# A change to a kernel

A Trainium2 kernel in raw Bass. Each change is traced through the code before it is run; then its result is given, and at the end why.

## The inputs

From the reference program:

~~~python
D_MODEL = 2048
BATCH = 1
SEQ = 256
DEPTH = 1
HEAD_DIM = 128
N_MIX_HEADS = D_MODEL // HEAD_DIM
A_HEADS = N_MIX_HEADS // 4
B_HEADS = (N_MIX_HEADS - A_HEADS) // 2
C_HEADS = N_MIX_HEADS - A_HEADS - B_HEADS
A_DK = HEAD_DIM
A_DV = HEAD_DIM
A_W = A_HEADS * A_DK
B_W = B_HEADS * HEAD_DIM
C_W = C_HEADS * HEAD_DIM
MIX_W = A_W + B_W + C_W
IN_SPLITS = [A_W, A_W, A_W, A_W, B_W, B_W, B_W, B_HEADS, C_W, C_W, C_W]
IN_COLS = sum(IN_SPLITS)
A_CHUNK = 64
B_Q_BLOCK = 128
C_BLOCK = 256
C_TOPK = 3
C_Q_BLOCK = 64
D_FF = 5632
CONV_W = 3
PLE_DIM = 256
EPS = 1e-6
TINY = 1e-30
NEG = -1e30
MIX_WIDTH = D_MODEL
BLOCK = 128
SWA_HEADS = 16
SWA_KV_HEADS = 2
SWA_HEAD_DIM = 64
SWA_GROUP = SWA_HEADS // SWA_KV_HEADS
WINDOW = 128
REL_BUCKETS = 32
REL_MAX_DIST = 128
MLA_HEADS = 8
MLA_Q_RANK = 384
MLA_KV_RANK = 128
MLA_NOPE_DIM = 128
MLA_ROPE_DIM = 64
MLA_V_DIM = 128
MLA_QK_DIM = MLA_NOPE_DIM + MLA_ROPE_DIM
ROPE_THETA = 10000.0
D_FF_2 = 4 * D_MODEL
OFF_SWA_Q = 0
def setup_inputs(seed=0):
    out = dict(first_inputs(seed))
    for name, value in second_inputs(seed + 1).items():
        if name != "x":
            out[name + "_2"] = value
    return out
def setup_inputs(seed=0):
    import zlib
    import numpy as np
    out = dict(_drawn_inputs(seed))
    spreads = {}
    factors = {'attn_norm': 3.946,
     'fox_bf': 4.395,
     'hgrn_onorm': 8.0,
     'fox_qnorm': 8.0,
     'fox_knorm': 8.0,
     'moba_qnorm': 8.0,
     'moba_knorm': 8.0,
     'ffn_norm': 4.233,
     'conv_b': 8.0,
     'ple_norm': 64.0,
     'b_mod_2': 5.096,
     'attn_norm_g_2': 8.0,
     'swa_sinks_2': 200.0,
     'rel_bias_2': 12.301,
     'mla_q_norm_g_2': 31.587,
     'mla_kv_norm_g_2': 38.469,
     'mlp_norm_g_2': 22.836,
     'final_norm_g_2': 21.845}
    for name, (base, spread) in spreads.items():
        noise = np.random.default_rng([zlib.crc32(name.encode()), seed]).standard_normal(out[name].shape)
        drawn = base * np.exp(spread * noise) if base else spread * noise
        out[name] = __import__('jax').numpy.asarray(drawn.astype(out[name].dtype))
    for name, factor in factors.items():
        out[name] = (out[name] * factor).astype(out[name].dtype)
    return out
~~~

## The kernel

This version passes the check below. Parts that the changes do not touch are left out, as marked.

~~~python
from contextlib import ExitStack
import numpy as np
import concourse.bass as bass
from concourse import mybir
F32 = mybir.dt.float32
F32R = mybir.dt.float32r
ACT = mybir.ActivationFunctionType
ALU = mybir.AluOpType
AX = mybir.AxisListType
P = 128
T = 256
DM = 2048
KB = DM // P
EPS = 1e-6
TINY = 1e-30
NEG = -1e30
HD = 128
A_H, B_H, C_H = 4, 6, 6
D_FF = 5632
D_FF2 = 8192
SWA_H, SWA_D, SWA_KV = 16, 64, 2
MLA_H, MLA_N, MLA_R = 8, 128, 64
MLA_QR, MLA_KVR = 384, 128
# ... lines 24 to 31 left out
U_A, U_B, U_C = 16, 19, 18
# ... lines 33 to 35 left out
U_IN2 = 15
# ... lines 37 to 39 left out
UNITS = U_A + U_B + U_C + 2 * U_OUT + U_FFN1 + U_PLEP + U_PLEG + U_IN2 + U_UQ + U_UKV + 2 * U_OUT + U_FFN2
RAW = 4
HS = 4
LOOK = 3
NMOD = 2 * 6 * KB
MOD_SLOTS = 2
COLS = {}
# ... lines 47 to 53 stand in the diff
def stages(*names):
    return {n: i + 1 for i, n in enumerate(names)}
class Counts:
    def __init__(self, eng, **start):
        self.eng, self.n, self.i, self.per = eng, dict(start), None, {}
    def val(self, name, value):
        step = self.per.get(name, 0)
        return value + self.i * step if step else value
    def loop(self, times, body, **per):
        before = dict(self.n)
# ... lines 64 to 85 left out
def build(nc, a):
    ctx = ExitStack()
    with ctx:
        base = [16512]
        def at(name, shape, off_kb, dt=F32):
            return nc.alloc_sbuf_tensor_at(name, shape, dt, offset=base[0] + int(off_kb * 1024))
# ... lines 92 to 108 left out
        sec = at("sec", [P, 37, T], 144)
# ... lines 110 to 114 left out
        S0, S1 = 0, 19
        ident = at("ident", [P, P], 181)
        ones = at("ones", [P, P], 181.5)
        dist = at("dist", [P, T], 182)
        causal = at("causal", [P, T], 183)
        par = at("par", [P, NPAR], 184)
# ... lines 121 to 123 left out
        small = at("small", [P, 64], 187.125)
        stat = lambda J, n: small[:, 8 * (J % 3) + 2 * n:8 * (J % 3) + 2 * n + 2]
        fqt = small[:, 24:24 + 2 * B_H]
        gsc = at("gsc", [P, 2], 187.375)
        T0 = 187.5
# ... lines 129 to 138 left out
        kq = at("kq", [P, A_H, T], T0 + 4)
        atd = at("atd", [P, 2, 512], T0 + 8)
        at01 = at("at01", [P, 512], T0 + 12)
        vtok = at("vtok", [P, 2, 512], T0 + 14)
        hmask = at("hmask", [P, 8, P], 128 + 8)
        prob = at("prob", [P, 3, 3 * P], T0)
        probT = at("probT", [P, 2, 3 * P], T0 + 4.5)
        vt = at("vt", [P, 2 * P], T0 + 9)
# ... lines 147 to 154 stand in the diff
        hsqh = at("hsqh", [P, 2, 512], T0 + 10, F32R)
        hrs = at("hrs", [P, T], T0 + 4)
        hpair = at("hpair", [P, T], T0 + 5, F32R)
        strip = at("strip", [P, 2 * B_H - 1 + P], T0 + 19, F32R)
        apair = at("apair", [P, T], T0 + 1, F32R)
        pick = at("pick", [P, 2 * B_H], T0 + 19.625, F32R)
# ... lines 161 to 189 left out
        PS = [ctx.enter_context(nc.psum_tensor(f"ps{i}", [P, 512], F32)) for i in range(8)]
# ... lines 191 to 194 left out
        s_round, s_split, s_used, s_evac = map(sem, ("hi_rounded", "lo_ready", "half_used", "block_taken"))
        s_modl = [sem(f"mod_loaded{i}") for i in range(MOD_SLOTS)]
        s_modu, s_mod = sem("mod_used"), sem("mod_ready")
        s_dch = sem("dve_chain")
# ... lines 199 to 207 left out
        s_pick, s_fT, s_fq = sem("selectors_ready"), sem("gate_sums_transposed"), sem("gate_sums_by_query")
# ... lines 209 to 214 left out
        s_hsq, s_hss, s_hrms, s_hr, s_hb, s_hn, s_qk = map(sem, (
# ... lines 216 to 220 left out
        s_vT, s_vt, s_fa, s_fv = map(sem, ("v_transposed", "v_tokens", "gate_act", "gate_dve"))
# ... lines 222 to 234 left out
        cols = lambda name: par[:, COLS[name][0]:COLS[name][0] + COLS[name][1]]
# ... lines 236 to 238 left out
        FIRST = {}
# ... lines 240 to 265 left out
            if kind == "quad":
                return [(2 * h + b, [(4 * b + k, k) for k in range(4)], True, True) for b in range(2)]
            raise ValueError(kind)
        NBLK = {"full": 1, "eight": 2, "quad": 4}
        XPAIR = [xs[:, k, :, :] for k in range(KB)]
        XFFN = XPAIR[0:8] + [xc[:, k, :, :] for k in range(8)]
# ... lines 272 to 281 stand in the diff
        SCALED["ffn2"] = SCALED["in2"] + U_IN2
        hpairs = lambda buf, n=CH: [buf[:, j, :, :] for j in range(n)]
        EARLY_SUMS = 2
        FIRST_BLOCKS, ENTRY_SUMS = 4, {5: (0, 1), 6: (2,), 7: (3,)}
        MOD_UNIT = 5
        JOB_LAG = 3
        LEVELS = LVL + [128]
        FOX_V, FOX_J, MOBA_N = 7, 13, 2 * U_C - 9
# ... lines 290 to 302 left out
        LATE_MODS = 18
# ... lines 304 to 307 left out
        swa_steps = lambda i: [s for s, at_half in enumerate(SWA_STEP) if at_half == i]
        mla_steps = lambda i: share(MLA_H + JOB_LAG, i, MLA_J, 2 * U_OUT - 1)
        out_taken = lambda steps, i: [j - JOB_LAG for j in steps(i) if j >= JOB_LAG]
        qt = lambda t: slice(t * P, (t + 1) * P)
        into = lambda j: strip[:, 2 * B_H - 1 - j:2 * B_H - 1 - j + P]
        spread = lambda j: pick[:, j:j + 1].to_broadcast([P, P])
        low_rows = lambda n: slice(32, 32 + n)
        acc_cols = lambda t, first, n: acc[t][first // 1024][:, first % 1024:first % 1024 + n]
# ... lines 316 to 327 stand in the diff
                                          (spread(h), fkey[:, 0:keys(t)])],
                        bias=causal, scale=1.0, slope=None, sink=None, row=lambda t: fqt[:, B_H * t + h:B_H * t + h + 1],
                        v=[vfox[:, q, h * P:(h + 1) * P] for q in range(2)], rows=slice(0, P), out=mix[:, A_H + h, :])
        def moba_job(h):
            return dict(scores=lambda t: [(sec[:, S1 + h, qt(t)], sec[:, S1 + C_H + h, 0:keys(t)])],
                        bias=dist, scale=None, slope=SLOPES[h], sink=None,
                        v=[vmoba[:, q, h * P:(h + 1) * P] for q in range(2)], rows=slice(0, P), out=mix[:, A_H + B_H + h, :])
# ... lines 335 to 363 left out
        def _(sp):
            def load_x(g):
                sp.dma_start(x[:, 4 * g:4 * g + 4, :], a["x"][:, 4 * g:4 * g + 4, :]).then_inc(s_x[g], 16)
            sp.dma_start(par[:, :], a["par"]).then_inc(s_par, 16)
# ... lines 368 to 380 left out
            rounds, rest = divmod(UNITS - RAW, RAW)
# ... lines 382 to 398 left out
        def _(pool):
# ... lines 400 to 424 left out
            pool.wait_ge(s_used, 2 * FIRST["in2"][0])
# ... lines 426 to 438 left out
            pool.wait_ge(s_used, 2 * (FIRST["ffn2"][0] + 2 * CH))
            pool.dma_start(finrow[:, :], row(a["fin"])).then_inc(s_finr, 16)
        @block.tensor
        def _(pe):
            c, low_next = Counts(pe, h=0, b=0, hp=0), [False]
            def high_run(kind, src, half, hh, b, opens):
                hi = wh[:, hh % HS, :]
# ... lines 446 to 476 left out
            def unit(kind, src, xwait=None, between=None, joined=False, split=False, paired=False, turn=True):
# ... lines 478 to 481 left out
                for half in range(2):
# ... lines 483 to 486 left out
                    hi, lo = wh[:, hh % HS, :], wl[:, hh % HS, :]
                    for bi, tiles, first, last in gemm_blocks(kind, half):
# ... lines 489 to 491 left out
                        for n, (t, k) in enumerate(tiles):
                            if xwait is not None and (half == 0 or kind == "full"):
# ... lines 494 to 511 left out
                        if not joined and not split:
                            pe.wait_ge(s_split, c.val("h", hh + 1))
                            for n, (t, k) in enumerate(tiles):
                                m = nc.tensor.matmul(out[:, 0:T], lo[:, t * P:(t + 1) * P], src[k][:, 0, :], start=False,
                                                     stop=last and n == len(tiles) - 1, skip_group_check=True)
                    m.then_inc(s_used, 1)
                    c.n["h"] += 1
# ... lines 519 to 525 stand in the diff
                    pe.wait_ge(s_split, hh + 1)
# ... lines 527 to 539 stand in the diff
                    m.then_inc(s_used, 1)
                    c.n["h"] += 1
                if e == of - 1:
                    c.n["b"] += TOK_BANKS[width]
            def square_sums(n, i=0):
                pe.wait_ge(s_sqs, SUMS(n) + i + 1)
                nc.tensor.matmul(PS[4][:, 0:T], ones[:, :], summed_to(n, i), start=i == 0, stop=i == (0 if n else 3)).then_inc(s_ssq, 1)
            def head_norm(m, i):
# ... lines 548 to 556 left out
                if 6 <= i < 9:
                    pe.wait_ge(s_hr, m + 1)
                    for j in (2 * i - 12, 2 * i - 11):
                        if j >= 4:
                            pe.wait_ge(s_hn, 6 * m + j - 3)
# ... lines 562 to 594 left out
            def level(lv):
                pe.wait_ge(s_hv, HV[f"kq{lv}"] if lv else HV["silu_q"])
                for t in range(2 if lv < 128 else 1):
                    for h in range(A_H):
                        ks = (kq if lv else kk)[:, h, qt(t)]
# ... lines 600 to 602 left out
            def hgrn(i):
# ... lines 604 to 612 left out
                if i == H_END + 1:
                    pe.wait_ge(s_ha, HA["at01"])
                    pe.wait_ge(s_evac, FIRST["B"][1])
# ... lines 616 to 633 left out
            def first_blocks():
                for h in range(2 * FIRST_BLOCKS):
# ... lines 636 to 638 left out
                    hi, lo = wh[:, h % HS, :], wl[:, h % HS, :]
# ... lines 640 to 642 left out
                    for g in range(2):
                        low = []
                        for k in range(4 * g, 4 * g + 4):
# ... lines 646 to 648 left out
                            last = q == 1 and k == 7
# ... lines 650 to 670 left out
            def projection(u, between):
                if u in TOK:
                    token_unit(u, between)
                else:
                    unit("full", XPAIR, between=between, split=u in SPLIT_COLS)
            for u in range(FIRST_BLOCKS, U_A + U_B):
# ... lines 677 to 691 stand in the diff
                projection(U_A + U_B + u, lambda q: fox(2 * u + q))
            def moba(i):
                for j in moba_steps(i):
                    if j == JOB_LAG:
                        pe.wait_ge(s_evac, FIRST["out"][1])
                    if j == 0:
                        pe.wait_ge(s_hn, 12)
# ... lines 699 to 705 left out
            def down(buf, between=lambda i: None, last=False):
                c.n["hp"] += CH
                pe.wait_ge(s_h, c.n["hp"])
                for g in range(4):
# ... lines 710 to 713 left out
                    for i, (e, ts) in enumerate([(e, (t,)) for t in range(2) for e in range(4)] if apart else
# ... lines 715 to 719 left out
                        for n in range(2):
                            k = 2 * e + n
                            hi, lo = (w[:, hh % HS, 512 * n:512 * (n + 1)] for w in (wh, wl))
# ... lines 723 to 741 left out
            def sums_back(m):
                pe.wait_ge(s_evac, FIRST["ffn1"][1] + 2 * CH * NC1 + CH * (NC1 - 1) + CH_LAST + 2 * (m // 2 + 1))
# ... lines 744 to 766 left out
            for _ in range(2 * U_PLEP):
                hh, b = c.n["h"], c.n["b"]
                pe.wait_ge(s_split, hh + 1)
                for q in range(2):
                    pe.wait_ge(s_evac, b + q - 3)
                    for r in range(2):
                        out = PS[(b + q) % 4][:, r * T:(r + 1) * T]
                        for k in range(2):
                            w = slice((4 * q + 2 * r + k) * P, (4 * q + 2 * r + k + 1) * P)
                            hi, lo = wh[:, hh % HS, w], wl[:, hh % HS, w]
# ... lines 777 to 795 left out
            def swa(i):
                if i == 4:
                    square_sums(N_ATTN2)
                if i == VT_AT:
                    pe.wait_ge(s_rr, 1)
                    pe.wait_ge(s_evac, FIRST["in2"][1] + SWA_V + 1)
# ... lines 802 to 804 left out
                if i == LAT + 1:
# ... lines 806 to 810 left out
                    nc.tensor.matmul(PS[7][:, T:2 * T], ones[:, :], hsq4[:, 3, :], start=True, stop=True).then_inc(s_hss, 1)
# ... lines 812 to 823 left out
            for n in range(2 * (U_UQ + U_UKV)):
# ... lines 825 to 845 left out
                for q in range(nb):
                    pe.wait_ge(s_evac, b + q - 3)
                    if n in VALUE_HALF:
                        out, xh, xl = PS[(b + q) % 4], src[0][:, 0, qt(q)], src[0][:, 1, qt(q)]
                        hi, lo = wh[:, hh % HS, 0:512], wl[:, hh % HS, 0:512]
# ... lines 851 to 854 left out
                    for r in range(2):
                        out = PS[(b + q) % 4][:, r * T:(r + 1) * T]
                        for k, pair in enumerate(src):
                            t = (2 * q + r) * len(src) + k
                            hi, lo = wh[:, hh % HS, t * P:(t + 1) * P], wl[:, hh % HS, t * P:(t + 1) * P]
# ... lines 860 to 884 left out
        def _(act):
# ... lines 886 to 914 left out
            def half_copy(tmps):
                u = c.n["u"]
                c.n["u"] += 1
                if u in TOK:
                    width, e, of = TOK[u][2:]
# ... lines 920 to 956 left out
            def root(n):
                act.wait_ge(s_ssq, SUMS(n + 1))
                nc.scalar.activation(RSTD[n][:, 0:T], PS[4][:, 0:T], ACT.Sqrt, scale=1.0 / DM, bias=col("eps")).then_inc(s_rms, 1)
# ... lines 960 to 972 left out
            def his(phase, dsts, srcs):
                act.wait_ge(s_used, 2 * FIRST[phase][0])
                for d, s in zip(dsts, srcs):
                    nc.scalar.activation(d[:, 0, :], s, ACT.Copy).then_inc(s_yh, 1)
            def add_bias(phase, j, dst, fn=ACT.Identity):
                act.wait_ge(s_scl, SCALED[phase] + j + 1)
                nc.scalar.activation(dst, tb[:, j % 2, 0:T], fn, bias=tb[:, j % 2, T:T + 1]).then_inc(s_evac, 1)
            def head_norm(m, s0, i):
# ... lines 981 to 987 left out
                if i == 4:
                    act.wait_ge(s_hss, 6 * m + 6)
                    nc.scalar.activation(hrs[:, :], PS[6][:, 0:T], ACT.Sqrt, scale=1.0 / HD, bias=col("eps")).then_inc(s_hrms, 1)
            def job_step(j0, make, n, j):
                if 0 <= j - 3 < n:
                    d, J = make(j - 3), j0 + j - 3
                    act.wait_ge(s_pv, J + 1)
                    nc.scalar.activation(d["out"], PS[7][d["rows"], 0:T], ACT.Copy).then_inc(s_oe, 1)
                if 0 <= j - 2 < n:
# ... lines 997 to 1000 left out
                    nc.scalar.activation(probT[:, J % 2, :], PS[6][:, 0:3 * P], ACT.Copy).then_inc(s_pt, 1)
# ... lines 1002 to 1022 left out
            def entry(i):
# ... lines 1024 to 1027 left out
                if i == 2:
                    act.wait_ge(s_c, 16)
                    nc.scalar.activation(cexp[:, :], crow[:, :], ACT.Exp, scale=-1.0).then_inc(s_cact, 1)
# ... lines 1031 to 1035 left out
            def hgrn(i):
                k, r = divmod(i - H_LV, H_STEP)
                if i == H_EXP:
                    act.wait_ge(s_scl, A_H)
                    nc.scalar.activation(kq[:, :, :], f4, ACT.Exp, scale=-1.0).then_inc(s_ha, 1)
                    act.wait_ge(s_hv, HV["lb_d"])
                    nc.scalar.activation(small[:, 20:24], small[:, 16:20], ACT.Exp).then_inc(s_ha, 1)
                if i == H_LN:
                    act.wait_ge(s_hv, HV["ln_in"])
                    nc.scalar.activation(f4, f4, ACT.Ln)
                    nc.scalar.activation(kq[:, :, :], kq[:, :, :], ACT.Ln, scale=1.0 / LN_SPLIT).then_inc(s_ha, 1)
                if i == H_SIGQ:
                    act.wait_ge(s_hv, HV["w_free_q"])
                    act.wait_ge(s_scl, 2 * A_H)
                    nc.scalar.activation(kq[:, :, :], q4, ACT.Sigmoid).then_inc(s_ha, 1)
                if i == H_GATE:
                    act.wait_ge(s_scl, SCALED["B"])
                    nc.scalar.activation(gsig[:, :, :], g4, ACT.Sigmoid).then_inc(s_ha, 1)
                if r == 1 and 0 <= k < len(LEVELS):
                    act.wait_ge(s_hv, HV[f"dec{LEVELS[k]}"])
                    nc.scalar.activation(kq[:, :, :], kq[:, :, :], ACT.Exp).then_inc(s_ha, 1)
                if i == H_END:
                    act.wait_ge(s_hp, HP["lvl128"])
                    nc.scalar.activation(at01[:, :], PS[4][:, :], ACT.Copy).then_inc(s_ha, 1)
# ... lines 1060 to 1065 left out
                if i == H_END + 2:
                    act.wait_ge(s_hp, HP["var"])
                    nc.scalar.activation(kk[:, 0, :], PS[4][:, 0:T], ACT.Sqrt, scale=1.0 / HD, bias=col("eps")).then_inc(s_ha, 1)
# ... lines 1069 to 1074 left out
            for u in range(FIRST_BLOCKS, U_A):
                step(between=lambda q: hgrn(2 * u + q), first=low_half_a)
            for u in range(U_A, U_A + U_B):
                step(between=lambda q: hgrn(2 * u + q), first=low_half_a)
            def fox(i):
                if i == 0:
                    act.wait_ge(s_hv, HV["done"])
# ... lines 1082 to 1101 stand in the diff
                    act.wait_ge(s_scl, SCALED["C"] + 2 * C_H)
                head_norm(1, S1, i - MOBA_N)
                if 0 <= i - MIX_AT < 4:
                    his("C", XMIX["out"][2 * (i - MIX_AT):], [mix[:, 2 * (i - MIX_AT) + k, :] for k in range(2)])
            for u in range(U_C):
                step(between=lambda q: fox(2 * u + q), first=low_half_a)
            def moba(i):
# ... lines 1109 to 1149 left out
            def h_hi(buf, j):
                c.n["y"] += 1
                act.wait_ge(s_hy, c.val("y", c.n["y"]))
                nc.scalar.activation(buf[:, j, 0, :], yf[:, (c.n["y"] - 1) % 2, :], ACT.Copy).then_inc(s_hh, 1)
# ... lines 1154 to 1168 left out
            def hi_p():
                act.wait_ge(s_p, 16)
                for k in range(2):
                    nc.scalar.activation(XP[k][:, 0, :], pin[:, k, :], ACT.Copy).then_inc(s_yh, 1)
# ... lines 1173 to 1187 left out
            def proj_take(n):
                act.wait_ge(s_used, c.n["h"])
                act.wait_ge(s_evac, FIRST["plep"][1] + 2 * n)
                for q in range(2):
                    nc.scalar.activation(mix[:, 4 * n + 2 * q:4 * n + 2 * q + 2, :].rearrange("p a t -> p (a t)"),
                                         PS[(FIRST["plep"][1] + 2 * n + q) % 4][:, :], ACT.Copy).then_inc(s_evac, 1)
# ... lines 1194 to 1212 left out
            def sigmoid(j):
                act.wait_ge(s_scl, SCALED["pleg"] + j + 1)
                nc.scalar.activation(yf[:, j % 2, :], yf[:, j % 2, :], ACT.Sigmoid).then_inc(s_ps, 1)
            c.n["b"] = FIRST["pleg"][1]
            def shifted(j):
                if j == 1:
                    act.wait_ge(s_used, 2 * FIRST["pleg"][0])
# ... lines 1220 to 1245 left out
            def swa(i):
# ... lines 1247 to 1249 left out
                if i == LAT + 1:
                    act.wait_ge(s_hss, 14)
                    for k in range(2):
                        nc.scalar.activation(hvr[:, k, :], PS[7][:, k * T:(k + 1) * T], ACT.Sqrt,
                                             scale=1.0 / (MLA_QR, MLA_KVR)[k], bias=col("eps")).then_inc(s_hrms, 1)
# ... lines 1255 to 1293 left out
            def relu2(n):
# ... lines 1295 to 1298 left out
                act.wait_ge(s_evac, FIRST["ffn2"][1] + n + 1)
# ... lines 1300 to 1305 left out
            def x_by_token(i):
                if i < 8:
                    g, t = divmod(i, 2)
                    act.wait_ge(s_xT, i + 1)
                    nc.scalar.activation(xt[:, t, 512 * g:512 * (g + 1)], PS[4 + i % 4][:, :], ACT.Copy).then_inc(s_xtok, 1)
# ... lines 1311 to 1327 left out
            for t in range(2):
# ... lines 1329 to 1334 left out
                for q in range(2):
                    b = y[:, t, 512 * q:512 * (q + 1)]
                    nc.scalar.activation(b, b, ACT.Copy, scale=rcol[:, t:t + 1]).then_inc(s_fina, 1)
# ... lines 1338 to 1344 left out
        def _(dve):
            c = Counts(dve, h=0, b=0, c=0, m=0, g=0, y=0, l=0, t=0, k=0, a=0)
            def link(*ins):
                for i in ins:
                    i.then_inc(s_dch, 1)
                c.n["c"] += len(ins)
                dve.wait_ge(s_dch, c.val("c", c.n["c"]))
            def sub(h):
                if h < 2 * UNITS:
                    dve.wait_ge(s_round, c.val("h", h + 1))
                    if h // 2 in SPLIT_COLS:
# ... lines 1356 to 1358 left out
                        nc.vector.tensor_tensor(high, full[:, :, o:e], high.bitcast(F32), ALU.subtract).then_inc(s_split, 1)
                        return
                    nc.vector.tensor_tensor(wl[:, h % HS, :], raw[:, (h // 2) % RAW, (h % 2) * 1024:(h % 2 + 1) * 1024],
                                            wh[:, h % HS, :].bitcast(F32), ALU.subtract).then_inc(s_split, 1)
            def half(before=None, after=None, pre=None):
# ... lines 1364 to 1375 left out
            def bank():
                c.n["b"] += 1
                return PS[(c.n["b"] - 1) % 4]
# ... lines 1379 to 1381 left out
            def take_scaled(dst, tmps, by):
# ... lines 1383 to 1385 left out
                nc.vector.tensor_tensor(tmp, bank()[:, 0:T], tmp, ALU.add).then_inc(s_evac, 1)
                dve.wait_ge(s_evac, c.val("b", c.n["b"]))
                nc.vector.tensor_tensor(dst, tmp, by[:, 0:T], ALU.mult).then_inc(s_scl, 1)
                c.n["a"] += 1
                c.n["t"] += 1
            def take_tokens(u):
                tile, at_col, width, e, of = TOK[u]
                if e < of - 1:
                    return
# ... lines 1395 to 1401 stand in the diff
                else:
                    ps = bank()
                    for t in range(2):
                        m = nc.vector.tensor_scalar(tile[:, t, at_col:at_col + T], ps[:, t * T:(t + 1) * T],
                                                    rtok[:, t:t + 1], None, ALU.mult)
                    m.then_inc(s_evac, 1)
            def sum_halves(tmps):
# ... lines 1409 to 1411 left out
                nc.vector.tensor_tensor(tmp, bank()[:, 0:T], tmp, ALU.add).then_inc(s_evac, 1)
                c.n["a"] += 1
            def scale_sum(dst, tmps, by):
                n = c.n["t"]
                dve.wait_ge(s_evac, n + 1)
                nc.vector.tensor_tensor(dst, tmps[:, n % tmps.shape[1], :], by[:, 0:T], ALU.mult).then_inc(s_scl, 1)
# ... lines 1418 to 1421 left out
            def add_joined(ks):
                for k in ks:
                    nc.vector.tensor_tensor(x[:, k, :], bank()[:, 0:T], x[:, k, :], ALU.add).then_inc(s_evac, 1)
# ... lines 1425 to 1440 left out
            def mods(n):
                for j in range(n):
                    m = c.n["m"]
                    dve.wait_ge(s_modl[m % 2], 16 * (m // 2 + 1))
                    nc.vector.tensor_tensor_reduce(out=modraw[:, m % 2, :], in0=modraw[:, m % 2, :],
                                                   in1=cb[:, (m % 2) * 1024:(m % 2 + 1) * 1024],
                                                   scale=1.0, scalar=0.0, op0=ALU.mult, op1=ALU.add,
# ... lines 1448 to 1473 left out
            def lo_x(name, ks):
                for k in ks:
                    dve.wait_ge(s_yh, XS[name] + k + 1)
                    b = XOF[name][k]
                    nc.vector.scalar_tensor_tensor(b[:, 1, 0:T], x[:, k, :], GAIN[name][:, k:k + 1],
                                                   b[:, 0, 0:T].bitcast(F32), ALU.mult, ALU.subtract).then_inc(s_xs, 1)
            def shift_lo(n, shift):
                dve.wait_ge(s_sh, 2 * n + 1)
                nc.vector.tensor_tensor(xd[:, :, 1, T:T + 2], shift.unsqueeze(2).to_broadcast([P, KB, 2]),
                                        xd[:, :, 0, T:T + 2].bitcast(F32), ALU.subtract).then_inc(s_sh, 1)
            def take_rstd(phase, j, by):
                if j >= 2:
                    dve.wait_ge(s_evac, FIRST[phase][1] + j - 1)
                nc.vector.tensor_tensor(tb[:, j % 2, :], bank()[:, 0:T + 2], by[:, :], ALU.mult).then_inc(s_scl, 1)
            def lo(ready, pair, src, shift=None):
                dve.wait_ge(s_yh, ready + 1)
                hi = pair[:, 0, :].bitcast(F32)
# ... lines 1491 to 1495 left out
            def square_adds(n, g):
                pair, other = sq[:, g % 2, 0:2, :], sq[:, 1 - g % 2, 0:2, :]
                dve.wait_ge(s_sq, 4 * n + g + 1)
                nc.vector.tensor_tensor(pair, pair, sq[:, g % 2, 2:4, :], ALU.add).then_inc(s_sqh, 1)
                dve.wait_ge(s_sqh, 4 * n + g + 1)
                if n and g:
                    nc.vector.tensor_tensor(pair, pair, other, ALU.add).then_inc(s_sqr, 1)
                    dve.wait_ge(s_sqr, MERGES(n) + g)
                if not n or g == 3:
                    if n:
                        dve.wait_ge(s_ssq, max(4, SUMS(n - 1)))
                    nc.vector.tensor_tensor(summed_to(n, g), pair[:, 0, :], pair[:, 1, :], ALU.add).then_inc(s_sqs, 1)
# ... lines 1508 to 1520 left out
            def head_norm(m, s0, gq, gk, i):
                if 0 <= i < 3:
                    for j in (2 * i, 2 * i + 1):
                        dve.wait_ge(s_hsq, 6 * m + j + 1)
                        nc.vector.tensor_tensor(hsql[:, j % 2, :], hsq[:, j % 2, :], hsqh[:, j % 2, :].bitcast(F32),
                                                ALU.subtract).then_inc(s_hlow, 1)
# ... lines 1527 to 1550 left out
                            m = nc.vector.scalar_tensor_tensor(prob[:, J % 3, part(t)], s, d["scale"], b, ALU.mult, ALU.add)
# ... lines 1552 to 1560 left out
                        m = nc.vector.tensor_scalar(stat(J, 0), stat(J, 3), d["sink"], -1.0, ALU.max, ALU.mult)
# ... lines 1562 to 1603 left out
            def decays(k):
# ... lines 1605 to 1613 left out
                nc.vector.tensor_tensor(left(kq[:, :, :], lv), end, left(b, lv), ALU.subtract).then_inc(s_hv, 1)
                mask = hmask[:, 0 if prev == 0 else 1 + LVL.index(prev), :].unsqueeze(1).to_broadcast([P, A_H, P])
                for t in range(2):
                    ps = PS[4 + t][:, :].rearrange("p (h s) -> p h s", h=A_H)
# ... lines 1618 to 1628 left out
            def hgrn(i):
                k, r = divmod(i - H_LV, H_STEP)
                if i == H_ROOT + 1:
                    dve.wait_ge(s_rspread, 1)
                    nc.vector.tensor_copy(rtok, PS[5][:, 0:2]).then_inc(s_rtok, 1)
                if i == H_EXP:
                    nc.vector.tensor_tensor(lbd, cols("lb"), cols("lb"), ALU.subtract).then_inc(s_hv, 1)
# ... lines 1636 to 1653 left out
                if i == H_SCAN:
                    dve.wait_ge(s_ha, HA["ln"])
                    nc.vector.tensor_tensor(f4, f4, kq[:, :, :], ALU.add).then_inc(s_hv, 1)
# ... lines 1657 to 1669 left out
                if i == H_PICK:
# ... lines 1671 to 1674 left out
                    for o in (0, 32):
                        rows = slice(o, o + 2 * B_H)
                        nc.vector.tensor_copy(pick[rows, :], ident[rows, rows])
                        nc.vector.tensor_copy(strip[:, 2 * B_H - 1 + o:2 * B_H + o], ones[:, 0:1]).then_inc(s_pick, 1)
# ... lines 1679 to 1717 left out
            fulls(U_A, keep_first, between=lambda i: (entry(i), hgrn(i)), late=3)
            def first_mod(i):
                if i == 2 * MOD_UNIT:
                    dve.wait_ge(s_cb, 16)
            taken_b, taken_c = keep(S0, U_A), keep(S1, U_A + U_B)
            fulls(U_B, lambda j: taken_b(j, j), lambda j: j >= MOD_UNIT, lambda i: (hgrn(2 * U_A + i), first_mod(i)))
# ... lines 1724 to 1748 stand in the diff
                    for k in (2 * (i - MIX_AT) - 2, 2 * (i - MIX_AT) - 1):
                        lo(XS["mix"] + k, XMIX["out"][k], mix[:, k, :])
            def fox_jobs(i):
                for j in fox_steps(i):
                    if j == 0:
                        dve.wait_ge(s_fq, 1)
# ... lines 1755 to 1772 left out
            def conv(j):
# ... lines 1774 to 1777 left out
                nc.vector.scalar_tensor_tensor(cv[:, q, :], hg[:, q, 0:T], w(0), cv[:, q, :], ALU.mult, ALU.add).then_inc(s_conv, 1)
# ... lines 1779 to 1790 left out
            def h_lo(buf, j):
                l = c.n["l"]
                dve.wait_ge(s_hh, c.val("l", l + 1))
                nc.vector.tensor_tensor(buf[:, j, 1, :], yf[:, l % 2, :], buf[:, j, 0, :].bitcast(F32),
                                        ALU.subtract).then_inc(s_h, 1)
# ... lines 1796 to 1841 left out
            def sums_to_x(m):
                dve.wait_ge(s_accT, m + 1)
                b = x[:, 2 * m:2 * m + 2, :].rearrange("p a t -> p (a t)")
                nc.vector.tensor_tensor(b, PS[4 + m % 4][:, :], b, ALU.add).then_inc(s_accx, 1)
# ... lines 1846 to 1864 left out
            dve.wait_ge(s_evac, FIRST["down1"][1])
# ... lines 1866 to 1884 left out
                i = nc.vector.tensor_tensor(m, m, cols("bmod")[:, n0 * KB:n1 * KB], ALU.add)
# ... lines 1886 to 1894 left out
            rest = NMOD - LATE_MODS - c.n["m"]
# ... lines 1896 to 2033 left out
            def sum_step(chunk, g, t):
# ... lines 2035 to 2039 left out
                nc.vector.tensor_tensor(gated[:, n % 2, :], bank()[:, :], g2row[:, cols_g], ALU.mult).then_inc(s_evac, 1)
                dve.wait_ge(s_evac, c.n["b"])
                nc.vector.tensor_tensor(xt[:, t, cols_g], xt[:, t, cols_g], gated[:, n % 2, :], ALU.add).then_inc(s_xa, 1)
# ... lines 2043 to 2056 left out
            def final(i):
# ... lines 2058 to 2060 left out
                if i == 2 * CH - 2:
                    dve.wait_ge(s_lsq, 6)
                    link(nc.vector.tensor_reduce(pre, ssq.rearrange("p (t g) -> p t g", g=4)[:, :, 0:3], AX.X, ALU.add))
                    nc.vector.tensor_scalar(pre, pre, 1.0 / DM, col("eps"), ALU.mult, ALU.add).then_inc(s_pre, 1)
# ... lines 2065 to 2084 left out
def kernel(**inputs):
# ... lines 2086 to 2091 left out
    def tiles(m):
        k, n = m.shape
        return m.reshape(k // P, P, n // P, P).transpose(2, 1, 0, 3)
    w = np.zeros((UNITS, P, 2, 8, P), f32)
    at = [0]
    def put(t, per_half):
        b, _, k, _ = t.shape
        if per_half == 0:
            w[at[0]:at[0] + b] = t.reshape(b, P, 2, 8, P)
            at[0] += b
        else:
            t = t.reshape(b // (2 * per_half), 2, per_half, P, k, P).transpose(0, 3, 1, 2, 4, 5)
            n = t.shape[0]
            w[at[0]:at[0] + n, :, :, 0:per_half * k] = t.reshape(n, P, 2, per_half * k, P)
            at[0] += n
    def put_rows(t):
        t = t.transpose(2, 1, 0, 3)
        for first, nb in ((0, 4), (4, t.shape[2] - 4)):
            if nb:
                ks = 8 // nb
                part = t[:, :, first:first + nb, :].reshape(nb, 2, ks, P, nb * P).transpose(0, 3, 1, 2, 4)
                w[at[0]:at[0] + nb] = part.reshape(nb, P, 2, 8, P)
                at[0] += nb
    def put_by_rows(t):
        t = t.transpose(2, 1, 0, 3)
        for first in range(0, t.shape[2], 4):
# ... lines 2118 to 2121 left out
    def row_halves_apart(n):
        t = w[0:n].transpose(2, 0, 1, 3, 4).copy()
        w[0:n] = t.reshape(n, 2, P, 8, P).transpose(0, 2, 1, 3, 4)
    w_in = i["w_in"][0]
    a_w, b_w, c_w = A_H * HD, B_H * HD, C_H * HD
    o = 4 * a_w + 3 * b_w
    put(tiles(w_in[:, a_w:2 * a_w]), 0)
    row_halves_apart(A_H)
# ... lines 2130 to 2139 stand in the diff
        put(tiles(i["w_out"][0])[:, :, k:k + KB // 2, :], 1)
    gate, up, down = (i[k][0] for k in ("w_gate", "w_up", "w_down"))
    n = CH * P
    for c in range(NC1 + 1):
        put(tiles(gate[:, c * n:(c + 1) * n]), 0)
        if c:
            put_by_rows(tiles(down[(c - 1) * n:c * n, :]))
# ... lines 2147 to 2163 left out
    first = at[0] - U_UQ - U_UKV
# ... lines 2165 to 2178 left out
    par = np.zeros((P, NPAR), f32)
    def param(name, v):
        o, k = COLS[name]
        par[:, o:o + k] = v.reshape(k, P).T
    for name, key in (("attn", "attn_norm"), ("ffn", "ffn_norm"), ("ple", "ple_norm"), ("attn2", "attn_norm_g_2"),
                      ("mlp2", "mlp_norm_g_2"), ("fq", "fox_qnorm"), ("fk", "fox_knorm"),
# ... lines 2185 to 2191 stand in the diff
    par[:, COLS["conv"][0]:] = taps.transpose(2, 1, 0).reshape(P, -1)
    p_, j_ = np.arange(P)[:, None], np.arange(T)[None, :]
    seen = j_ <= P + p_
    dist = np.where(seen, -(P + p_ - j_), -1e33).astype(f32)
    causal = np.where(seen, 0.0, NEG).astype(f32)
    s_, t_ = np.arange(P)[:, None], np.arange(P)[None, :]
    hmask = np.stack([s_ == t_] + [(s_ // (2 * m) == t_ // (2 * m)) & (s_ // m % 2 == 0) & (t_ // m % 2 == 1)
# ... lines 2199 to 2206 left out
    half = MLA_R // 2
# ... lines 2208 to 2233 left out
~~~

## The check

Each version is built for the chip and then run in the instruction-level simulator with its race detector on. The run must end, and the outputs must be finite and agree with the reference within bounds. A version can fail by a data race, a semaphore race, a deadlock, NaN or inf, wrong values, a read of memory that it has not written, or a refusal by the build. The simulator fills memory that was never written with NaN and refuses most reads of bytes that still belong to an earlier tile.

## Change 1, to the kernel above

~~~diff
--- before.py
+++ after.py
@@ -47,7 +47,7 @@
 _n = 0
 for _name, _k in (("attn", 16), ("ffn", 16), ("ple", 16), ("attn2", 16), ("mlp2", 16),
                   ("fq", 1), ("fk", 1), ("mq", 1), ("mk", 1), ("onorm", 1), ("lb", 4),
-                  ("qn", 3), ("kvn", 1), ("bf", 1), ("sink", 16), ("eps", 1), ("bmod", 96), ("conv", 4 * (D_FF // P))):
+                  ("qn", 3), ("kvn", 1), ("bf", 6), ("sink", 16), ("eps", 1), ("bmod", 96), ("conv", 4 * (D_FF // P))):
     COLS[_name] = (_n, _k)
     _n += _k
 NPAR = _n
@@ -147,8 +147,10 @@
         vfox = at("vfox", [P, 2, B_H * HD], 144 + 2 * B_H)
         vmoba = at("vmoba", [P, 2, C_H * HD], 144 + 19 + 2 * C_H)
         rtok = small[:, 40:42]
-        gtmp = at("gtmp", [B_H, T], T0 + 17)
-        fsum = at("fsum", [B_H, T], T0 + 17)
+        upper = at("upper", [P, T], T0 + 17)
+        glog = at("glog", [P, 2, P], T0 + 15)
+        gz = small[:, 42:42 + 2 * B_H]
+        gexp = at("gexp", [P, 2 * B_H], 187.4375)
         fkey = at("fkey", [P, T], T0 + 18, F32R)
         hsq = at("hsq", [P, 2, 512], T0)
         hsql = at("hsql", [P, 2, 512], T0 + 6, F32R)
@@ -272,10 +274,10 @@
         XP = [px[:, k, :, :] for k in range(2)]
         XD = [xd[:, k, :, :] for k in range(KB)]
         XOF = {"attn": XPAIR, "ffn": XFFN, "ple": XPAIR, "attn2": XD, "mlp2": XD}
-        SPLIT_COLS = {U_A + U_B - 1: (32, 64), FIRST["in2"][0] + U_IN2 - 1: (64, P)}
+        SPLIT_COLS = {FIRST["in2"][0] + U_IN2 - 1: (64, P)}
         XLAT = [xlat[:, k, :, :] for k in range(4)]
         XMIX = {"out": [xm[:, k, :, :] for k in range(KB // 2)] + XPAIR[8:16], "out2": XPAIR[8:16] + XPAIR[0:8]}
-        SCALED = {"B": 3 * A_H, "C": 3 * A_H + 2 * B_H + 1}
+        SCALED = {"B": 3 * A_H, "C": 3 * A_H + 2 * B_H}
         SCALED["out"] = SCALED["C"] + 2 * C_H
         SCALED["pleg"] = SCALED["out"] + 2 * (D_FF // P)
         SCALED["in2"] = SCALED["pleg"] + U_PLEG
@@ -316,12 +318,16 @@
         part = lambda t: slice(P * t, P * (2 * t + 1))
         keys = lambda t: P * (t + 1)
         TOK = {}
+        GATED = T + B_H
         for first, n, tile in ((8, A_H, vtok), (U_A + 2 * B_H, B_H, vfox), (U_A + U_B + 2 * C_H, C_H, vmoba)):
             for k in range(4):
                 TOK[first + k] = (tile, 0, 512, k, 4)
-            for k in range(n - 4):
-                TOK[first + 4 + k] = (tile, 512, T, k, 2)
-        TOK_BANKS = {512: 2, T: 1}
+            width, of = (GATED, 3) if tile is vfox else (T, 2)
+            for k in range(of if n > 4 else 0):
+                TOK[first + 4 + k] = (tile, 512, width, k, of)
+        TOK_BANKS = {512: 2, GATED: 2, T: 1}
+        rows_of = lambda width, n: range(*((0, 3, 6, 9, 12, 14, 16)[n:n + 2] if width == GATED else
+                                           (1024 // width * n, 1024 // width * (n + 1))))
         assert all(n in (4, 6) for n in (A_H, B_H, C_H))
         def fox_job(h):
             return dict(scores=lambda t: [(sec[:, S0 + h, qt(t)], sec[:, S0 + B_H + h, 0:keys(t)]),
@@ -519,7 +525,6 @@
                 c.n["b"] += NBLK[kind]
             def token_unit(u, between):
                 tile, at_col, width, e, of = TOK[u]
-                ks = 1024 // width
                 for half in range(2):
                     between(half)
                     hh, b = c.n["h"], c.n["b"]
@@ -527,13 +532,12 @@
                     if e == half == 0:
                         for q in range(TOK_BANKS[width]):
                             pe.wait_ge(s_evac, b + q - 3)
-                    for n in range(ks):
-                        k = ks * (2 * e + half) + n
+                    for n, k in enumerate(rows_of(width, 2 * e + half)):
                         xh, xl = XPAIR[k][:, 0, :], XPAIR[k][:, 1, :]
                         hi, lo = (w[:, hh % HS, n * width:(n + 1) * width] for w in (wh, wl))
                         for t in range(2):
-                            out = PS[(b + t) % 4][:, :] if width == 512 else PS[b % 4][:, t * T:(t + 1) * T]
-                            opens = k == 0 and (width == 512 or t == 0)
+                            out = PS[b % 4][:, t * T:(t + 1) * T] if width == T else PS[(b + t) % 4][:, 0:width]
+                            opens = k == 0 and (width > T or t == 0)
                             nc.tensor.matmul(out, xh[:, qt(t)], hi, start=opens, stop=False, skip_group_check=True)
                             nc.tensor.matmul(out, xh[:, qt(t)], lo, start=False, stop=False, skip_group_check=True)
                             m = nc.tensor.matmul(out, xl[:, qt(t)], hi, start=False, stop=k == KB - 1, skip_group_check=True)
@@ -677,15 +681,20 @@
                 projection(u, lambda q: hgrn(2 * u + q))
             def fox(i):
                 head_norm(0, i - 1)
+                if i == FOX_J - 1:
+                    pe.wait_ge(s_hn, 6)
+                    pe.wait_ge(s_fv, 2)
+                    tri, rest = upper[:, 0:P], upper[:, P:T]
+                    nc.tensor.matmul(PS[7][:, T:2 * T], glog[:, 0, :], upper[:, :], start=True, stop=False)
+                    nc.tensor.matmul(PS[7][:, T + P:2 * T], glog[:, 1, :], tri, start=False, stop=True)
+                    nc.tensor.matmul(PS[7][:, 0:B_H], tri, glog[:, 0, 0:B_H], start=True, stop=True)
+                    nc.tensor.matmul(PS[7][:, B_H:2 * B_H], rest, glog[:, 0, 0:B_H], start=True, stop=False)
+                    nc.tensor.matmul(PS[7][:, B_H:2 * B_H], tri, glog[:, 1, 0:B_H], start=False, stop=True).then_inc(s_fT, 1)
                 for j in fox_steps(i):
                     if j == JOB_LAG:
                         pe.wait_ge(s_evac, FIRST["C"][1] - 1)
                     if j == 0:
-                        pe.wait_ge(s_hn, 6)
                         pe.wait_ge(s_qk, 1)
-                        for t in range(2):
-                            m = nc.tensor.transpose(PS[7][:, B_H * t:B_H * (t + 1)], fsum[:, qt(t)], ident[0:B_H, 0:B_H])
-                        m.then_inc(s_fT, 1)
                     job_step(J_FOX, fox_job, B_H, j)
                 head_norm(1, i - MOBA_N)
             for u in range(U_C):
@@ -1082,20 +1091,18 @@
                     act.wait_ge(s_scl, SCALED["C"])
                 if i != 1:
                     head_norm(0, S0, max(i - 1, 0))
-                if i == FOX_V - 1:
-                    nc.scalar.activation(gtmp[:, :], sec[32:32 + B_H, S0 + 18, :], ACT.Copy).then_inc(s_fa, 1)
-                if i == FOX_V + 1:
+                if i == FOX_V:
+                    act.wait_ge(s_evac, FIRST["C"][1])
+                    nc.scalar.activation(gexp[:, :], gz, ACT.Abs).then_inc(s_fa, 1)
+                    act.wait_ge(s_fa, 1)
+                    nc.scalar.activation(gexp[:, :], gexp[:, :], ACT.Exp, scale=-1.0).then_inc(s_fa, 1)
+                if i == FOX_V + 2:
                     act.wait_ge(s_fv, 1)
-                    nc.scalar.activation(gtmp[:, :], sec[0:B_H, S0 + 18, :], ACT.Abs).then_inc(s_fa, 1)
-                    act.wait_ge(s_fa, 2)
-                    nc.scalar.activation(gtmp[:, :], gtmp[:, :], ACT.Exp, scale=-1.0).then_inc(s_fa, 1)
-                if i == FOX_V + 3:
-                    act.wait_ge(s_fv, 2)
-                    nc.scalar.activation(gtmp[:, :], gtmp[:, :], ACT.Ln).then_inc(s_fa, 1)
+                    nc.scalar.activation(gexp[:, :], gexp[:, :], ACT.Ln).then_inc(s_fa, 1)
+                if i == FOX_J - 1:
+                    act.wait_ge(s_fT, 1)
+                    nc.scalar.activation(fqt, PS[7][:, 0:2 * B_H], ACT.Copy).then_inc(s_fq, 1)
                 for j in fox_steps(i):
-                    if j == 0:
-                        act.wait_ge(s_fT, 1)
-                        nc.scalar.activation(fqt, PS[7][:, 0:2 * B_H], ACT.Copy).then_inc(s_fq, 1)
                     job_step(J_FOX, fox_job, B_H, j)
                 if i == MOBA_N:
                     act.wait_ge(s_oe, J_MOBA)
@@ -1395,7 +1402,13 @@
                 if tile is vtok:
                     dve.wait_ge(s_rtok, 1)
                     dve.wait_ge(s_cw, 16)
-                if width == 512:
+                if width == GATED:
+                    for t in range(2):
+                        ps = bank()
+                        nc.vector.tensor_scalar(tile[:, t, at_col:at_col + T], ps[:, 0:T], rtok[:, t:t + 1], None, ALU.mult)
+                        nc.vector.scalar_tensor_tensor(gz[:, B_H * t:B_H * (t + 1)], ps[:, T:GATED], rtok[:, t:t + 1], cols("bf"),
+                                                       ALU.mult, ALU.add).then_inc(s_evac, 1)
+                elif width == 512:
                     for t in range(2):
                         nc.vector.tensor_scalar(tile[:, t, 0:512], bank()[:, :], rtok[:, t:t + 1], None, ALU.mult
                                                 ).then_inc(s_evac, 1)
@@ -1724,25 +1737,25 @@
             dve.wait_ge(s_const, 48)
             link(nc.vector.tensor_scalar(gsc[:, 0:1], cols("fq"), HD ** -0.5, None, ALU.mult),
                  nc.vector.tensor_scalar(gsc[:, 1:2], cols("mq"), HD ** -0.5, None, ALU.mult))
-            z = sec[0:B_H, S0 + 18, :]
             def fox(i):
                 head_norm(0, S0, gsc[:, 0:1], cols("fk"), i - 1)
-                if i == FOX_V:
-                    dve.wait_ge(s_fa, 1)
-                    nc.vector.scalar_tensor_tensor(z, z, cols("bf")[0:B_H, :], gtmp[:, :], ALU.add, ALU.add).then_inc(s_fv, 1)
-                if i == FOX_V + 2:
+                if i == FOX_V - 1:
+                    link(nc.vector.memset(glog[:, :, :], 0.0), nc.vector.memset(upper[:, P:T], 1.0),
+                         nc.vector.tensor_scalar(upper[:, 0:P], causal[:, P:T], 0.0, None, ALU.is_lt))
+                    link(nc.vector.tensor_tensor(upper[:, 0:P], upper[:, 0:P], ident[:, :], ALU.add))
+                if i == FOX_V + 1:
+                    dve.wait_ge(s_fa, 2)
+                    link(nc.vector.tensor_scalar(gz, gz, 0.0, None, ALU.min))
+                    nc.vector.tensor_scalar(gexp[:, :], gexp[:, :], 1.0, None, ALU.add).then_inc(s_fv, 1)
+                if i == FOX_V + 3:
                     dve.wait_ge(s_fa, 3)
-                    link(nc.vector.tensor_scalar(z, z, 0.0, None, ALU.min))
-                    nc.vector.tensor_scalar(gtmp[:, :], gtmp[:, :], 1.0, None, ALU.add).then_inc(s_fv, 1)
-                if i == FOX_V + 4:
-                    dve.wait_ge(s_fa, 4)
-                    link(nc.vector.tensor_tensor(z, z, gtmp[:, :], ALU.subtract))
-                    link(nc.vector.tensor_tensor_scan(fsum[:, qt(0)], ones[0:B_H, :], z[:, qt(0)], 0.0, ALU.mult, ALU.add))
-                    link(nc.vector.tensor_tensor_scan(fsum[:, qt(1)], ones[0:B_H, :], z[:, qt(1)], fsum[:, P - 1:P],
-                                                      ALU.mult, ALU.add))
-                    hi = fkey[0:B_H, :]
-                    link(nc.vector.tensor_scalar(hi, fsum[:, :], -1.0, None, ALU.mult))
-                    nc.vector.scalar_tensor_tensor(fkey[low_rows(B_H), :], fsum[:, :], -1.0, hi.bitcast(F32),
+                    nc.vector.tensor_tensor(glog[:, :, 0:B_H], gz.rearrange("p (t h) -> p t h", h=B_H),
+                                            gexp[:, :].rearrange("p (t h) -> p t h", h=B_H), ALU.subtract).then_inc(s_fv, 1)
+                if i == FOX_J - 1:
+                    dve.wait_ge(s_fT, 1)
+                    hi, sums = fkey[0:B_H, :], PS[7][0:B_H, T:2 * T]
+                    link(nc.vector.tensor_scalar(hi, sums, -1.0, None, ALU.mult))
+                    nc.vector.scalar_tensor_tensor(fkey[low_rows(B_H), :], sums, -1.0, hi.bitcast(F32),
                                                    ALU.mult, ALU.subtract).then_inc(s_qk, 1)
                 head_norm(1, S1, gsc[:, 1:2], cols("mk"), i - MOBA_N)
                 if 0 < i - MIX_AT <= 4:
@@ -2130,10 +2143,13 @@
     put(tiles(w_in[:, 0:a_w]), 0)
     put_rows(tiles(w_in[:, 2 * a_w:3 * a_w]))
     put(tiles(w_in[:, 3 * a_w:o - b_w]), 0)
-    put_rows(tiles(w_in[:, o - b_w:o]))
-    gate_cols = np.zeros((DM, P), f32)
-    gate_cols[:, 0:B_H] = gate_cols[:, 32:32 + B_H] = w_in[:, o:o + B_H]
-    put(tiles(gate_cols), 0)
+    v_w = w_in[:, o - b_w:o + B_H]
+    put_rows(tiles(v_w[:, 0:4 * HD]))
+    last = v_w[:, 4 * HD:].reshape(KB, P, 2 * HD + B_H)
+    for n, (k0, k1) in enumerate(((0, 3), (3, 6), (6, 9), (9, 12), (12, 14), (14, 16))):
+        rows = last[k0:k1].transpose(1, 0, 2).reshape(P, -1)
+        w[at[0] + n // 2, :, n % 2].reshape(P, 8 * P)[:, 0:rows.shape[1]] = rows
+    at[0] += 3
     put(tiles(w_in[:, o + B_H:o + B_H + 2 * c_w]), 0)
     put_rows(tiles(w_in[:, o + B_H + 2 * c_w:o + B_H + 3 * c_w]))
     for k in (0, KB // 2):
@@ -2185,7 +2201,7 @@
                       ("mq", "moba_qnorm"), ("mk", "moba_knorm"), ("onorm", "hgrn_onorm"), ("lb", "lb_logits"),
                       ("qn", "mla_q_norm_g_2"), ("kvn", "mla_kv_norm_g_2"), ("bmod", "b_mod_2")):
         param(name, i[key])
-    par[0:B_H, COLS["bf"][0]] = i["fox_bf"][0]
+    par[:, COLS["bf"][0]:COLS["bf"][0] + B_H] = i["fox_bf"][0]
     par[:, COLS["eps"][0]] = EPS
     par[:, COLS["sink"][0]:COLS["sink"][0] + SWA_H] = i["swa_sinks_2"].reshape(-1)[order]
     taps = np.concatenate([i["conv_w"][0], i["conv_b"]], axis=0).reshape(4, -1, P)
~~~

### Trace

1. The hunks, in order.
 - `bf` grows from 1 to 6 columns, so NPAR goes from 383 to 388.
 - `gtmp`/`fsum` go. `upper` (T0+17), `glog` (T0+15), `gz` (`small` 42:54) and `gexp` (187.4375) arrive.
 - `SPLIT_COLS` loses the gate unit, and `SCALED["C"]` falls by one.
 - `TOK` gains width 262 over three units and two banks; `rows_of` gives the k ranges.
 - `token_unit` follows `rows_of`.
 - PE `fox` gets five matmuls into PS[7] at i=12, replacing two transposes.
 - ACT `fox` works on `gz`/`gexp`, and its `fqt` copy moves to i=12.
 - `take_tokens` has a GATED branch.
 - DVE `fox` builds `upper`, `glog` and `fkey`.
 - The host packs V and gate columns together and broadcasts `fox_bf`.

2. Unit count and weights. B had 12 + 4 + 2 + 1 = 19 units and now has 12 + 4 + 3 = 19, equal to `U_B`. Halves hold rows 0-2, 3-5, 6-8, 9-11, 12-13, 14-15. The longest is 3 × 262 = 786 columns of 1024. The host fills `w[at[0] + n // 2, :, n % 2]` with the same ranges, and `rows_of(width, 2 * e + half)` walks them identically. Every k from 0 to 15 is met once.

3. Banks. The old tail used one bank for V and one for the gate; the new tail uses two, so the 16 banks of B are kept. `opens` holds at k=0 for each t in its own bank. `if e == half == 0` waits for both banks, and `take_tokens` calls `bank()` twice with one `s_evac` increment each. Output [:, 0:262] is 1048 bytes, inside 2 KiB. The counts of `s_evac` agree. `half_copy` and the `FIRST` computation are partly unseen; the visible unpacking still fits the tuple.

4. Does `pe.wait_ge(s_evac, FIRST["C"][1] - 1)` now miss the second V bank? The number alone does. PE has, however, already waited on `s_fv` 2, which follows ACT's `act.wait_ge(s_evac, FIRST["C"][1])` through `s_fa`, so all of `vfox` is in place before the PV matmul.

5. Scaled count. The gate block was the only `s_scl` increment removed: 12 + 12 = 24 replaces 25, and the later entries derive from `SCALED["C"]`.

6. Space. `gexp` takes 48 bytes from 187.4375 and ends below T0 = 187.5; `gsc` ends at 187.383. `gz` ends at column 54 of 64, after `rtok`. `par` takes 388 × 4 = 1552 bytes from 184, ending at 185.516; its neighbour is in lines 121 to 123, left out. `upper` ends at T0+18 where `fkey` starts. `glog` occupies T0+15 to T0+16, above `hsqh`, which ends at T0+14. Both overlie `vtok`, whose use ends with the hgrn phase; the visible tail there (`HV["done"]`) precedes `fox`. Buffers in the omitted lines cannot be judged.

7. Gate chain. ACT i=7 waits for evacuation, takes Abs, waits `s_fa` 1, then Exp (2). DVE i=8 waits 2, clips `gz` through `link`, adds 1 (`s_fv` 1). ACT i=9 takes Ln (`s_fa` 3). DVE i=10 subtracts into `glog` (`s_fv` 2). This is min(z,0) − ln(1+exp(−|z|)), the log of the sigmoid. The memsets of `glog` and `upper` at i=6 end in `link`, so no NaN columns reach PE. The `bf` operand is filled on all 128 partitions by the host.

8. The triangle. `causal[:, P:T]` is negative exactly where column > partition, so `is_lt` gives the strict upper triangle and `ident` adds the diagonal. `glog0.T @ upper` gives prefix sums for the first 128 tokens and the block total for the rest; `glog1.T @ tri` adds the second block's prefix. Columns 0:12 give the same sums by token, matching `fqt[:, B_H * t + h]`.

9. Do later `start=True` matmuls in PS[7] spoil columns T:2T? The Trainium skill's PSUM page says `first_mm` clears written bits over the bank but not data. Both accumulations into T:2T are finished by then, and the pair into B_H:2*B_H runs with nothing between. Values hold. The first group stops only over T+P:2T; whether the check objects is not shown.

10. Deadlock at i=12? PE waits `s_hn` 6 and `s_fv` 2. On PE the last head-norm broadcasts occur at index 8 (i=9), and DVE calls `head_norm` for i=12 before waiting on `s_fT`. DVE's exact hn lines are omitted, but three broadcast steps ending at i=9 leave three further steps. No cycle appears in the printed lines.

11. Readers of PS[7]. PE increments `s_fT` once on the fifth matmul. ACT at i=12: `act.wait_ge(s_fT, 1)`, then `activation(fqt, PS[7][:, 0:2 * B_H], ...)` over partitions 0-127. DVE at i=12: `dve.wait_ge(s_fT, 1)`, then `sums = PS[7][0:B_H, T:2 * T]` read twice, partitions 0-5. Both are released by the same increment. Is either held for the other? ACT increments `s_fq`, but DVE waits on it only in `fox_jobs` at j == 0. DVE increments `s_qk`, which only PE waits for in the printed lines. Nothing orders the two engines.

12. Do disjoint columns save it? Both lie in one 2 KiB bank, and partitions 0-5 share quadrant 0 with ACT's read. The skill's PSUM page says a ScalarE read with a VectorE read of one bank and quadrant collides, disjoint columns included, and that software must keep them apart. The old version had only ACT reading PS[7] after `s_fT`; DVE worked on `fsum` in SBUF. The collision is new.

13. Is PS[7] overwritten too early? PE waits `s_qk` before job 0, covering DVE's reads. Its PV write needs `probT`, which ACT makes after the `fqt` copy. That side closes.

14. New operands. DVE takes one PSUM input per instruction; `fkey` rows 32-37 are written from partition-0 inputs that share a start quadrant. GpSimd is not involved.

15. Weighing: arithmetic, counts and semaphore chains hold. The one open fault is the unordered ACT and DVE access to bank PS[7] at i=12, present on every schedule as a missing order. The doubt is whether the detector counts two reads as a bank conflict; secondary doubts are the unseen neighbour of `par` and the group check. The forecast is a data race, as a PSUM bank conflict.

Verdict before the run: it fails with a data race (chance of passing: 45 in 100).

### Result

The version failed with a data race.

~~~text
PsumBankConflict: PSUM bank conflict (core 0): DVE READ(ps7) and the earlier Activation READ(ps7) both use PSUM bank 7, partitions 0-31, and nothing orders them: the earlier instruction is Activation instruction #175 and engine DVE is only synchronized with Activation instructions through #174.
Prior Instruction I-15244 : ACT Activation wait:S[gate_sums_transposed]>=1 out=[dt.float32@small_78_set+24:[[64, 128], [1, 12]]] in=[dt.float32@ps7_set:[[512, 128], [1, 12]], 0, 1, 0] func=ActivationFunctionType.Copy  update:S[gate_sums_by_query]++1
Current Instruction I-19267 : DVE TensorScalarPtr wait:S[gate_sums_transposed]>=1 out=[dt.float32r@fkey_103_set:[[256, 6], [1, 256]]] in=[dt.float32@ps7_set+256:[[512, 6], [1, 256]], -1] op0=AluOpType.mult reverse0=False op1=AluOpType.bypass reverse1=False apply_transpose=False is_tensor_scalar_addr=False is_scalar_tensor_tensor=False is_tensor_tensor_scan=False negate_second_output=False  update:S[dve_chain]++1
~~~

## Trying a fix

Steps 11 and 12 found it: at i == 12, Activation #175 (I-15244, `fqt` copy) and DVE I-19267 (`fkey`) both read bank 7, partitions 0-31, after `gate_sums_transposed`. DVE is synchronized only through #174, so it must wait for `gate_sums_by_query`, which #175 raises.

~~~diff
--- before.py
+++ after.py
@@ -1753,5 +1753,5 @@
                                             gexp[:, :].rearrange("p (t h) -> p t h", h=B_H), ALU.subtract).then_inc(s_fv, 1)
                 if i == FOX_J - 1:
-                    dve.wait_ge(s_fT, 1)
+                    dve.wait_ge(s_fq, 1)
                     hi, sums = fkey[0:B_H, :], PS[7][0:B_H, T:2 * T]
                     link(nc.vector.tensor_scalar(hi, sums, -1.0, None, ALU.mult))
~~~

`s_fq` reaches 1 only after the ScalarE copy, which itself waits for `s_fT`, so both DVE reads of PS[7] follow that copy and the matmuls. PE's later writes stay behind `s_qk`. No count changes, and the later wait in `fox_jobs` still holds. A cycle would need ACT to wait on later DVE work before its copy, and none is printed. Left-out neighbours of `par` and unchecked output values are the remaining risk. Chance of passing: 83 in 100.

The patched version passed the check.

The run confirms that with `s_fq` in place of `s_fT` the check passes; the patched version was not run on a chip. The patch cures the fault: the copy's own wait carries the order after PE's matmuls. It gives up the overlap of the two engines' reads, and DVE can no longer read before ACT's copy. "it must wait for `gate_sums_by_query`" is too strong: holding ACT's copy until `s_qk` would order the pair as well.

## Why change 1 failed

The deciding rule is on the Trainium skill's PSUM page: two engines may not use one bank and 32-partition quadrant at once, reads included, whatever the columns. Before the change DVE built `fkey` from `fsum` in SBUF, so `s_fT` released only ACT's copy.

A run on a chip can go wrong: the page reports `PSUM_COLLISION`, status 1004 and wrong data for overlapping ScalarE and VectorE reads. This pair was not run on a chip.

The trace in hindsight. The forecast was right, and steps 11 and 12 decided it. The recounts hold: 388 parameter columns, 24 scaled blocks up to the end of B, 16 banks, 786 columns in the longest half, `FOX_J - 1` equal to 12.

The message settles step 15's doubt whether two reads count as a conflict. The patched version changes only which semaphore DVE waits for and passes, so the build and the simulator accept what steps 6, 9 and 10 left open: `par`'s neighbour, the group that stops over part of its columns, and the `s_hn` wait. Steps 3, 6 and 10 leaned partly on left-out lines and said so or reasoned around them.

To carry over. When a change moves an operand into PSUM, list every engine that reads or writes its bank, whichever semaphore releases it, and check that no two of them touch the same 32-partition quadrant of that bank unordered, even if both only read disjoint columns.
